# A change to a kernel

A Trainium2 kernel in Tile for eight cores. Each change is traced through the code before it is run; then its result is given, and at the end why.

## The inputs

From the reference program:

~~~python
D_MODEL = 1024
BATCH = 1
SEQ = 1024
DEPTH = 2
N_META = 16
GRID_W = 64
EPS = 1e-6
N_FOURIER_GROUPS = 4
FOURIER_GROUP_DIM = 64
D_FOURIER = N_FOURIER_GROUPS * FOURIER_GROUP_DIM
N_Q_HEADS = 6
N_KV_HEADS = 2
HEAD_DIM = 128
Q_BLOCK = 128
ROPE_THETA = 10000.0
D_ATTN = N_Q_HEADS * HEAD_DIM
D_KV = N_KV_HEADS * HEAD_DIM
D_IN_AB = D_FOURIER + D_ATTN + 2 * D_KV
D_MIX_AB = D_FOURIER + D_ATTN
N_HGRN_HEADS = 8
HGRN_KEY_DIM = 128
HGRN_VAL_DIM = D_MODEL // N_HGRN_HEADS
D_HGRN_F = N_HGRN_HEADS * HGRN_KEY_DIM
D_HGRN_V = N_HGRN_HEADS * HGRN_VAL_DIM
D_IN_C = 3 * D_HGRN_F + 2 * D_HGRN_V
CHUNK = 64
D_FF = 4 * D_MODEL
N_EVEN = (DEPTH + 1) // 2
N_ODD = DEPTH // 2
kernel_name = 'hybrid_fourier_gqa_hgrn2_encoder'
_drawn_inputs = setup_float32
def setup_float32(seed: int = 0) -> dict:
    key = jax.random.key(0)
    ks = jax.random.split(key, 16)
    nrm = lambda k, shape, fan_in: jax.random.normal(k, shape, jnp.float32) * (fan_in ** -0.5)
    gain = lambda k, shape: 1.0 + 0.02 * jax.random.normal(k, shape, jnp.float32)
    return {
        'x': jax.random.normal(ks[0], (BATCH, SEQ, D_MODEL), jnp.float32),
        'meta_tokens': jax.random.normal(ks[1], (N_META, D_MODEL), jnp.float32),
        'mix_norm_gain': gain(ks[2], (DEPTH, D_MODEL)),
        'ab_w_in': nrm(ks[3], (N_EVEN, D_MODEL, D_IN_AB), D_MODEL),
        'ab_q_gain': gain(ks[4], (N_EVEN, HEAD_DIM)),
        'ab_k_gain': gain(ks[5], (N_EVEN, HEAD_DIM)),
        'ab_w_out': nrm(ks[6], (N_EVEN, D_MIX_AB, D_MODEL), D_MIX_AB),
        'c_w_in': nrm(ks[7], (N_ODD, D_MODEL, D_IN_C), D_MODEL),
        'c_lb_logits': 0.5 * jax.random.normal(ks[8], (DEPTH, 2, D_HGRN_F), jnp.float32),
        'c_o_gain': gain(ks[9], (N_ODD, D_HGRN_V)),
        'c_w_out': nrm(ks[10], (N_ODD, D_HGRN_V, D_MODEL), D_HGRN_V),
        'mlp_norm_gain': gain(ks[11], (DEPTH, D_MODEL)),
        'mlp_w1': nrm(ks[12], (DEPTH, D_MODEL, D_FF), D_MODEL),
        'mlp_w2': nrm(ks[13], (DEPTH, D_FF, D_MODEL), D_FF),
        'final_norm_gain': gain(ks[14], (D_MODEL,)),
    }
def setup_float32(seed=0):
    import zlib
    import numpy as np
    out = dict(_drawn_inputs(seed))
    spreads = {}
    factors = {'mix_norm_gain': 4.12,
     'ab_q_gain': 8.0,
     'ab_k_gain': 8.0,
     'c_lb_logits': 3.766,
     'c_o_gain': 22.396,
     'final_norm_gain': 8.235,
     'mlp_norm_gain': 5.954}
    for name, (base, spread) in spreads.items():
        noise = np.random.default_rng([zlib.crc32(name.encode()), seed]).standard_normal(out[name].shape)
        drawn = base * np.exp(spread * noise) if base else spread * noise
        out[name] = __import__('jax').numpy.asarray(drawn.astype(out[name].dtype))
    for name, factor in factors.items():
        out[name] = (out[name] * factor).astype(out[name].dtype)
    return out
def setup_inputs():
    return {k: jnp.asarray(v).astype(jnp.bfloat16) for k, v in setup_float32(0).items()}
~~~

## The kernel

This version passes the check below. Parts that the changes do not touch are left out, as marked.

~~~python
import numpy as np
import concourse.bass as bass
from concourse import mybir
BF = mybir.dt.bfloat16
FH = mybir.dt.float16
F32 = mybir.dt.float32
U8 = mybir.dt.uint8
AF = mybir.ActivationFunctionType
ALU = mybir.AluOpType
MESH = ("core_a", "core_b", "hbm")
GROUP = [list(range(8))]
EPS = 1e-6
LO, HI = -44.0, 80.0
def input_shard_spec():
    return {
        "x": (None, MESH, None),
        "c_lb_logits": (None, None, MESH),
        "c_o_gain": (None, MESH),
    }
def _dft():
    L = 1040
    glob = np.concatenate([16 + np.arange(1024), np.arange(16)])
    out = np.zeros((8, 128, 9, 260), np.float64)
    for c in range(8):
        tq = np.concatenate([16 + 128 * c + np.arange(128), 2 * c + np.arange(2)])
        ang = 2 * np.pi * ((glob[:, None] * tq[None, :]) % L) / L
        m = np.concatenate([np.cos(ang), np.sin(ang)], 1) / np.sqrt(L)
        for r in range(8):
            out[c, :, r] = m[r * 128:(r + 1) * 128]
        out[c, :16, 8] = m[1024:]
    return out.reshape(8, 128, 9 * 260).astype(np.float16)
def _dft64():
    a = 2 * np.pi * np.outer(np.arange(64), np.arange(64)) / 64
    z = np.zeros((2, 128, 128))
    for j in range(2):
        s = slice(64 * j, 64 * j + 64)
        z[0, s, s] = np.cos(a) / 8
        z[1, s, s] = -np.sin(a) / 8
    return z.astype(np.float16)
def _rope():
    inv = 10000.0 ** (-np.arange(32) / 32.0)
    n = np.arange(1024)
    ang = np.concatenate([(n // 64)[:, None] * inv, (n % 64)[:, None] * inv], -1)
    out = np.zeros((8, 128, 2, 146), np.float32)
    out[:, :, 0, 128:] = 1.0
# ... lines 46 to 52 left out
def _scan_tables():
    M = np.zeros((2, 128, 896))
    IK = np.zeros((2, 128, 512))
    ME = np.zeros((2, 128, 128))
    mask = np.zeros((128, 5, 128))
    rng = np.arange(128)
    for d in range(2):
        def put(col, lo, hi, sign=1.0):
            if hi >= lo:
                M[d, lo:hi + 1, col] += sign
        def pairs(h):
            for b in range(0, 128, 2 * h):
                for i in range(h):
                    yield (b + h - 1, b + i, b + h + i) if d == 0 else (b + h - 1, b + h + i, b + i)
        def put_pair(kc, qc, m, s, t):
            if d == 0:
                put(kc, s + 1, m)
                put(qc, m + 1, t)
            else:
                put(kc, m + 1, s - 1)
                put(qc, t, m)
            IK[d, s, kc] = -1
        L = LAY[d]
# ... lines 76 to 112 left out
LAY = [
# ... lines 114 to 116 left out
class InOrder:
    on = False
    def __init__(self, tc, engine):
        self.tc, self.engine, self.prev = tc, engine, None
    def __getattr__(self, name):
        fn = getattr(self.engine, name)
        def call(*args, **kwargs):
            inst = fn(*args, **kwargs)
            if name not in ("dma_start", "preload_act_table_set"):
                if InOrder.on and self.prev is not None:
                    self.tc.add_manual_dep(inst.ins, self.prev.ins.name,
                                           mybir.DependencyInfo(mybir.DependencyClass.NoSync, mybir.DependencyReason.DATA),
                                           reason="program order")
                self.prev = inst
            return inst
        return call
def kernel(tc, ins, outs):
# ... lines 134 to 146 left out
    def w3(name, i):
        return ins[name][i]
    gates_on = []
    def load(out, in_):
        dma = sp.dma_start(out=out, in_=in_)
        for trig in gates_on:
            tc.add_manual_dep(dma.ins, trig.ins.name,
                              mybir.DependencyInfo(mybir.DependencyClass.Sync, mybir.DependencyReason.DATA),
                              reason="weights queue behind the exchange")
    InOrder.on = True
    import contextlib
    with contextlib.ExitStack() as st:
# ... lines 159 to 162 left out
        xt = ap.tile([128, 1024], BF, name="xt")
        sp.dma_start(out=xt[:], in_=ins["x"][0])
        rowa = ap.tile([16, 128], BF, name="rowa")
        act.dma_start(out=rowa[:], in_=ins["mix_norm_gain"].rearrange("l (k p) -> (l k) p", p=128))
        idb = cp.tile([128, 128], BF, name="idb")
# ... lines 168 to 170 left out
        mt = ap.tile([18, 1024], BF, name="mt")
# ... lines 172 to 174 left out
        wkvu = wp.tile([128, 8, 768], BF, name="wkvu", tag="w")
        sp.dma_start(out=wkvu[:, :, 0:256], in_=wi[:, :, 1024:1280])
        rope = cp.tile([128, 2, 146], F32, name="rope")
        sp.dma_start(out=rope[:], in_=rope_c[bass.ds(pid, 1)].rearrange("o p (a f) -> p (o a) f", a=2))
        rowb = ap.tile([23, 128], BF, name="rowb")
# ... lines 180 to 184 left out
        wq = wp.tile([128, 8, 768], BF, name="wq", tag="w")
# ... lines 186 to 189 left out
        idh = cp.tile([128, 256], FH, name="idh")
        sp.dma_start(out=idh[:], in_=id_c[:, :])
        ones = cp.tile([128, 128], BF, name="ones")
        dve.memset(ones[:], 1.0)
        onec = cp.tile([128, 2], FH, name="onec")
        dve.memset(onec[:], 1.0)
        epst = cp.tile([128, 1], F32, name="epst")
        dve.memset(epst[:], EPS)
        hT = cp.tile([128, 8, 130], F32, name="hT")
        hm = cp.tile([128, 8, 130], BF, name="hm")
        hsq = cp.tile([128, 8, 130], BF, name="hsq")
        gv = cp.tile([128, 39], F32, name="gv")
        def rstd(dst, ssq, n, parts=128):
            act.activation(dst, ssq, AF.Ln, bias=epst[0:parts], scale=1.0 / n)
            act.activation(dst, dst, AF.Exp, scale=-0.5)
        def norm_dmajor(src, dst, g0, n, work, psum, tag, sq=None):
            sq = sq if sq is not None else work.tile([128, 8, n], BF, name="sq", tag="sq")
            ss = psum.tile([128, n], F32, name="ss", tag=tag)
            for hh in range(2):
                act.activation(sq[:, 4 * hh:4 * hh + 4, :], src[:, 4 * hh:4 * hh + 4, :], AF.Square)
            for k in range(8):
                pe.matmul(ss[:], lhsT=ones[:], rhs=sq[:, k, :], start=(k == 0), stop=(k == 7))
            rstd(ss[:], ss[:], 1024.0)
            for k in range(8):
                dve.scalar_tensor_tensor(out=dst[:, k, :], in0=src[:, k, :], scalar=gv[:, g0 + k:g0 + k + 1],
                                         in1=ss[:], op0=ALU.mult, op1=ALU.mult)
        def hold_after(tile, rhs, n):
            for _ in range(n):
                last = pe.prev
                mm = pe.matmul(tile, lhsT=ones[:], rhs=rhs, start=True, stop=True, skip_group_check=True)
                tc.add_manual_dep(mm.ins, last.ins.name,
                                  mybir.DependencyInfo(mybir.DependencyClass.NoSync, mybir.DependencyReason.DATA),
                                  reason="idle matmuls come last")
        def load_mlp(l):
# ... lines 224 to 226 left out
            for j in range(4):
                t = wp.tile([128, 8, 1024], BF, name="w1", tag="w")
# ... lines 229 to 232 left out
            for j in range(4):
                t = wp.tile([128, 8, 1024], BF, name="w2", tag="w")
# ... lines 235 to 237 left out
            return w1, w2
        def resid_gain(dst, src, y, m0, mn, g0, hg, sq, act_gains=True):
            sl = slice(m0, m0 + mn)
            n = y.shape[-1]
            dve.tensor_tensor(dst[:, sl, 0:n], src[:, sl, 0:n], y[:], op=ALU.add)
            for m in range(m0, m0 + mn):
                if m % 2 and act_gains:
                    act.activation(hg[:, m, :], dst[:, m, 0:n], AF.Copy, scale=gv[:, g0 + m:g0 + m + 1])
                else:
                    dve.tensor_scalar(hg[:, m, :], dst[:, m, 0:n], gv[:, g0 + m:g0 + m + 1], None, op0=ALU.mult)
            act.activation(sq[:, sl, :], dst[:, sl, 0:n], AF.Square)
        def mlp_up(w1, hg, sq, mid, n, work, psum):
            rs = work.tile([128, n], F32, name="rs", tag="rs")
            m0 = 0
            while m0 < 32:
                mn = min(3, 32 - m0)
                z = psum.tile([128, mn, n], F32, name="zm", tag="zm")
# ... lines 255 to 259 left out
                if m0 == 0:
                    ss = psum.tile([128, n], F32, name="ss", tag="zm")
                    for k in range(8):
                        pe.matmul(ss[:], lhsT=ones[:], rhs=sq[:, k, :], start=(k == 0), stop=(k == 7))
                    rstd(rs[:], ss[:], 1024.0)
                rl = work.tile([128, mn, n], F32, name="relu", tag="relu")
                dve.scalar_tensor_tensor(out=rl[:], in0=z[:], scalar=0.0, in1=rs[:].unsqueeze(1).to_broadcast([128, mn, n]),
                                         op0=ALU.max, op1=ALU.mult)
                done = act.activation(mid[:, m0:m0 + mn, :], rl[:], AF.Square)
                m0 += mn
            return done
        with s0:
            wk2 = s0.enter_context(tc.sbuf_pool(name="l0w", bufs=2))
            dft = ap.tile([128, 9, 260], FH, name="dft")
            c64 = ap.tile([128, 2, 128], FH, name="c64")
            mine = ap.tile([128, 768], FH, name="mine")
            every = ap.tile([128, 8, 768], FH, name="every")
            mkt = ap.tile([128, 2, 16], FH, name="mkt")
            mvu = ap.tile([128, 512], FH, name="mvu")
            pool.memset(mvu[:], 0.0)
            Pb = [ap.tile([128, 1152], FH, name="P%d" % i) for i in range(2)]
            for t in Pb:
                pool.memset(t[:, 1024:1152], 0.0)
            qT = ap.tile([128, 6, 130], FH, name="qT")
            mixT = ap.tile([128, 8, 130], BF, name="mixT")
            hn = ap.tile([128, 8, 146], FH, name="hn")
            tab = ap.tile([128, 4, 146], F32, name="tab")
            st8 = ap.tile([128, 4], F32, name="st8")
            sth = ap.tile([128, 2], F32, name="sth")
            dgx = ap.tile([128, 2, 128], FH, name="dgx")
            with tc.psum_pool(name="psA2", bufs=2) as ps2, tc.psum_pool(name="psA", bufs=1) as ps:
                def bank(tag):
                    return (ps if tag in ("ob", "mo") else ps2).tile([128, 1024 if tag == "s" else 512], F32, name="b_" + tag, tag=tag)
                def hold(n):
                    for _ in range(n):
                        pe.matmul(idle[:, 0:128], lhsT=ones[:], rhs=ones[:], start=True, stop=True, skip_group_check=True)
                idle = bank("s")
                hold(28)
                junk = wk2.tile([128, 1024], BF, name="junk0", tag="junk0")
                dve.scalar_tensor_tensor(out=junk[:, 0:512], in0=xt[:, 0:512], scalar=1.0, in1=xt[:, 0:512], op0=ALU.mult, op1=ALU.mult,
                                         accum_out=sth[:, 0:1])
                act.activation(junk[:, 512:1024], xt[:, 512:1024], AF.Square, accum_out=sth[:, 1:2])
                dve.tensor_tensor(st8[:, 0:1], sth[:, 0:1], sth[:, 1:2], op=ALU.add)
                tpa = ps.tile([128, 1024], BF, name="tpa", tag="mo")
                pe.transpose(tpa[:, 0:16], rowa[:], idb[0:16, 0:16])
                dve.tensor_copy(gv[:, 0:16], tpa[:, 0:16])
                for i, n in enumerate((128, 18)):
                    if i == 1:
                        junk = wk2.tile([128, 1024], BF, name="junk1", tag="junk0")
                        act.activation(junk[0:18], mt[:], AF.Square, accum_out=st8[0:18, 2:3])
                    rstd(st8[0:n, 2 * i + 1:2 * i + 2], st8[0:n, 2 * i:2 * i + 1], 1024.0, n)
                    dve.tensor_scalar(dgx[0:n, i, 0:n], idb[0:n, 0:n], st8[0:n, 2 * i + 1:2 * i + 2], None, op0=ALU.mult)
                def spread(t4, k0, i):
                    src, n, o = ((xt, 128, 0), (mt, 18, 128))[i]
                    for k in range(k0, min(k0 + 3, 8)):
                        o_ = 146 * (k - k0) + o
                        pe.matmul(t4[:, o_:o_ + n], lhsT=src[:, k * 128:k * 128 + 128], rhs=dgx[0:n, i, 0:n],
                                  start=True, stop=True, skip_group_check=True)
                def gained(t4, k0):
                    for k in range(k0, min(k0 + 3, 8)):
                        z = t4[:, 146 * (k - k0):146 * (k - k0) + 146]
                        if k in (2, 4, 7):
                            act.activation(hn[:, k, :], z, AF.Copy, scale=gv[:, k:k + 1])
                        else:
                            dve.tensor_scalar(hn[:, k, :], z, gv[:, k:k + 1], None, op0=ALU.mult)
                t4 = [bank(t) for t in ("t", "t", "ob")]
                hold(10)
                for i in range(2):
                    for j in range(3):
                        spread(t4[j], 3 * j, i)
                    if i == 0:
                        hold(4)
                for j in range(3):
                    gained(t4[j], 3 * j)
                def rope_norm(z, nh, n, a, dst, bk="ob", fill=lambda: None, mid=lambda: None):
                    sq = wk2.tile([128, nh, n], BF, name="sq2", tag="sq2")
                    act.activation(sq[:], z, AF.Square)
                    fill()
                    ss = bank(bk)[:, 0:nh * n].rearrange("p (h n) -> p h n", h=nh)
                    pe.matmul(ss[:], lhsT=ones[:], rhs=sq[:], start=True, stop=True)
                    rstd(ss[:], ss[:], 128.0)
                    t1 = wk2.tile([128, nh, n], F32, name="t1", tag="t1")
                    sw = wk2.tile([128, nh, n], F32, name="sw", tag="sw")
                    c_b = tab[:, 2 * a, 0:n].unsqueeze(1).to_broadcast([128, nh, n])
                    s_b = tab[:, 2 * a + 1, 0:n].unsqueeze(1).to_broadcast([128, nh, n])
                    dve.tensor_tensor(t1[:], z, c_b, op=ALU.mult)
                    mid()
                    dve.tensor_tensor(sw[0:64], z[64:128], s_b[64:128], op=ALU.mult)
                    dve.tensor_tensor(sw[64:128], z[0:64], s_b[0:64], op=ALU.mult)
                    (dve if a else pool).tensor_tensor(t1[:], t1[:], sw[:], op=ALU.add)
                    def last():
                        for (d, sl) in dst:
                            dve.tensor_tensor(d, t1[:, :, sl], ss[:, :, sl], op=ALU.mult)
                    return last
                def fourier(j):
                    fa = bank("t")[:, 0:260]
                    for r in range(9):
                        u = every[:, r, 512 + 128 * j:640 + 128 * j] if r < 8 else mvu[:, 256 + 128 * j:384 + 128 * j]
                        pe.matmul(fa, lhsT=u, rhs=dft[:, r, :],
                                  start=(r == 0), stop=(r == 8))
                    fs = wk2.tile([128, 260], BF, name="fs", tag="fs")
                    act.copy(fs[:], fa)
                    return fs
                def fourier_end(j, fs, o0):
                    fy = obt[:, o0:o0 + 130]
                    pe.matmul(fy, lhsT=c64[:, 0, :], rhs=fs[:, 0:130], start=True, stop=False, skip_group_check=True)
                    pe.matmul(fy, lhsT=c64[:, 1, :], rhs=fs[:, 130:260], start=False, stop=True, skip_group_check=True)
                    act.copy(mixT[:, j, :], fy)
                def meta_values():
                    mv = bank("ob")
                    for k in range(8):
                        pe.matmul(mv[0:16], lhsT=hn[:, k, 130:146], rhs=wkvu[:, k, 256:768], start=(k == 0), stop=(k == 7))
                    return mv
                def raw_transposes(hh, tag="t"):
                    t4 = (ps2 if tag == "t" else ps).tile([128, 1024], BF, name="t4r", tag=tag)
                    for k in range(4):
                        kk = 4 * hh + k
                        pe.transpose(t4[:, 130 * k:130 * k + 128], xt[:, kk * 128:kk * 128 + 128], idb[:])
                        pe.transpose(t4[:, 130 * k + 128:130 * k + 130], mt[0:2, kk * 128:kk * 128 + 128], idb[0:2, 0:2])
                    act.copy(hT[:, 4 * hh:4 * hh + 4, :].rearrange("p k t -> p (k t)"), t4[:, 0:520])
                tpb = ps.tile([128, 1024], BF, name="tpb", tag="mo")
                pe.transpose(tpb[:, 0:23], rowb[:], idb[0:23, 0:23])
                dve.tensor_copy(gv[:, 16:39], tpb[:, 0:23])
                for a in (1, 0):
                    for i in range(2):
                        (dve if a else pool).tensor_scalar(tab[:, 2 * a + i, :], rope[:, i, :], gv[:, 32 + a:33 + a], None, op0=ALU.mult)
                kv_exchange = contextlib.ExitStack()
                cc = kv_exchange.enter_context(tc.collective(replica_groups=GROUP, shared_outs=[every[:]], sems=2))
                r0, r1 = cc.sems
                zk = bank("s")[:, 0:292].rearrange("p (h t) -> p h t", h=2)
                for k in range(8):
                    hold(2)
                    for h in range(2):
                        pe.matmul(zk[:, h, :], lhsT=wkvu[:, k, 128 * h:128 * h + 128], rhs=hn[:, k, :],
                                  start=(k == 0 and h == 0), stop=(k == 7), skip_group_check=True)
                rope_norm(zk, 2, 146, 1, [(mine[:, 0:256].rearrange("p (h t) -> p h t", h=2), slice(0, 128)),
                                             (mkt[:], slice(130, 146))], fill=lambda: raw_transposes(0))()
                i1 = cc.remote_dma_broadcast_einops(every[:, :, 0:256], mine[:, 0:256], remote_sem=r1,
                                                    repeat="R p f -> S p R f")
                def queries(g):
                    zq = bank("ts"[1 - g])[:, 0:390].rearrange("p (h t) -> p h t", h=3)
                    for h in range(3):
                        c0 = (3 * g + h) * 128
                        for k in range(8):
                            pe.matmul(zq[:, h, :], lhsT=wq[:, k, c0:c0 + 128], rhs=hn[:, k, 0:130],
                                      start=(k == 0), stop=(k == 7))
                    return zq
                zq0 = queries(0)
                vu = bank("s")[:, 0:512]
                def project_vu(k0, k1):
                    for k in range(k0, k1):
                        pe.matmul(vu, lhsT=hn[:, k, 0:128], rhs=wkvu[:, k, 256:768], start=(k == 0), stop=(k == 7))
                rope_norm(zq0, 3, 130, 0, [(qT[:, 0:3, :], slice(0, 130))], fill=lambda: project_vu(0, 2))()
                project_vu(2, 8)
                vu_copied = act.copy(mine[:, 256:768], vu)
                i0 = cc.remote_dma_broadcast_einops(every[:, :, 256:768], mine[:, 256:768], remote_sem=r0,
                                                    repeat="R p f -> S p R f")
                wo = wp.tile([128, 8, 1024], BF, name="wo", tag="w")
# ... lines 418 to 423 left out
                SC = float(128 ** -0.5)
                qm = ap.tile([128, 2, 32], FH, name="qm")
                pool.memset(qm[:], 0.0)
                def meta_queries():
                    for g in range(2):
                        pool.tensor_copy(qm[:, g, 0:6].rearrange("p (h t) -> p h t", h=3), qT[:, 3 * g:3 * g + 3, 128:130])
                def q_parts(c):
                    if c < 6:
                        return [(c // 3, qT[:, c, 0:128], 0, 128)]
                    return [(g, qm[:, g, :], 32 * g, 32) for g in range(2)]
                mo = bank("mo")
                mmeta = mo[:, 0:112].rearrange("p (c t) -> p c t", c=7)
                mxm = ap.tile([128, 7], F32, name="mxm")
                mx = ap.tile([128, 7], F32, name="mx")
                nb = ap.tile([128, 7], F32, name="nb")
                ls = ap.tile([128, 7, 4], F32, name="ls")
                def meta_scores(c0, c1):
                    for c in range(c0, c1):
                        for (g, q, p0, n) in q_parts(c):
                            pe.matmul(mmeta[p0:p0 + n, c, :], lhsT=q, rhs=mkt[:, g, :], start=True, stop=True, skip_group_check=True)
                    n = 128 if c0 < 6 else 64
                    dve.reduce_max(mxm[0:n, c0:c1], mmeta[0:n, c0:c1, :], axis=mybir.AxisListType.X)
                def scores(c):
                    s_ = bank("s")
                    for (g, q, p0, n) in q_parts(c):
                        for hf in range(2):
                            pe.matmul(s_[p0:p0 + n, 512 * hf:512 * hf + 512], lhsT=q,
                                      rhs=every[:, 4 * hf:4 * hf + 4, 128 * g:128 * g + 128], start=True, stop=True)
                    return s_
                def rowmax(c, s_):
                    np_ = 128 if c < 6 else 64
                    dve.reduce_max(mx[0:np_, c:c + 1], s_[0:np_, :], axis=mybir.AxisListType.X)
                    dve.tensor_scalar(nb[0:np_, c:c + 1], mx[0:np_, c:c + 1], mxm[0:np_, c:c + 1], -SC, op0=ALU.max, op1=ALU.mult)
                def probs(c, s_):
                    np_ = 128 if c < 6 else 64
                    P = Pb[POS[c] % 2]
                    act.activation(P[0:np_, 0:1024], s_[0:np_, :], AF.Exp, scale=SC, bias=nb[0:np_, c:c + 1], accum_out=ls[0:np_, c, 0:1])
                    act.activation(P[0:np_, 1024:1040], mmeta[0:np_, c, :], AF.Exp, scale=SC, bias=nb[0:np_, c:c + 1],
                                   accum_out=ls[0:np_, c, 1:2])
                    return P
                def diag(c):
                    n = 128 if c < 6 else 64
                    dve.tensor_tensor(ls[0:n, c, 2:3], ls[0:n, c, 0:1], ls[0:n, c, 1:2], op=ALU.add)
                    dve.reciprocal(ls[0:n, c, 3:4], ls[0:n, c, 2:3])
                    dg = wk2.tile([128, 128], FH, name="dg", tag="dg")
                    dve.tensor_scalar(dg[0:n, 0:n], idh[0:n, 0:n], ls[0:n, c, 3:4], None, op0=ALU.mult)
                    return dg
                ORDER = [0, 1, 2, 6, 3, 4, 5]
                POS = {c: i for i, c in enumerate(ORDER)}
                def transposes(c, P, dg):
                    n = 128 if c < 6 else 64
                    ts = []
                    for r0 in (0, 4):
                        t = bank("t").rearrange("p (r t) -> p r t", r=4)
                        for _ in range(6 if r0 == 0 and 1 <= POS[c] < 4 else 0):
                            pe.matmul(t[:, 0, :], lhsT=ones[:], rhs=ones[:], start=True, stop=True)
                        ts.append(t)
                        for r in range(4):
                            k0 = (r0 + r) * 128
                            pe.matmul(t[:, r, 0:n], lhsT=P[0:n, k0:k0 + 128], rhs=dg[0:n, 0:n], start=True, stop=True)
                    tm = mo[:, 128 + 128 * (POS[c] % 2):128 + 128 * (POS[c] % 2) + n]
                    pe.matmul(tm, lhsT=P[0:n, 1024:1152], rhs=dg[0:n, 0:n], start=True, stop=True, skip_group_check=True)
                    return ts + [tm]
                def values(c, PT):
                    for g in ([c // 3] if c < 6 else [0, 1]):
                        o0 = 128 * (POS[c] % 4) + (0 if c < 6 else 6 * g)
                        o = yb[:, 512:640] if POS[c] == 6 else obt[:, o0:o0 + (128 if c < 6 else 6)]
                        sl = slice(0, 128) if c < 6 else slice(32 * g, 32 * g + 6)
                        for r in range(9):
                            vv = every[:, r, 256 + 128 * g:384 + 128 * g] if r < 8 else mvu[:, 128 * g:128 * g + 128]
                            pe.matmul(o, lhsT=vv, rhs=PT[:, r, sl], start=(r == 0), stop=(r == 8),
                                      skip_group_check=True)
                def mixed(c):
                    o = yb[:, 512:640] if POS[c] == 6 else obt[:, 128 * (POS[c] % 4):128 * (POS[c] % 4) + 128]
                    if c < 6:
                        act.copy(mixT[:, 2 + c, 0:128], o)
                    else:
                        act.copy(mixT[:, 2:8, 128:130], o[:, 0:12].rearrange("p (h t) -> p h t", h=6))
                def out_proj(ks, pieces, ks0=None):
                    for k in ks:
                        for (m0, mn, y) in pieces:
                            for m in range(mn):
                                pe.matmul(y[:, m, :], lhsT=wo[:, k, (m0 + m) * 128:(m0 + m) * 128 + 128], rhs=mixT[:, k, :],
                                          start=(k == ks0 and m == 0), stop=(k == 7), skip_group_check=True)
                Ss, Ps, PTs, dgs = {}, {}, {}, {}
                at = dict(enumerate(ORDER))
                zq1 = queries(1)
                InOrder.on = False
                cc.wait_inc(r1, i1, acquire=[every[:, :, 0:256]])
                InOrder.on = True
                meta_scores(0, 3)
                def first_scores():
                    Ss[0] = scores(at[0])
                q1_last = rope_norm(zq1, 3, 130, 0, [(qT[:, 3:6, :], slice(0, 130))], bk="t", fill=first_scores,
                                    mid=lambda: rowmax(at[0], Ss[0]))
                q1_last()
                Ss[1] = scores(at[1])
                raw_transposes(1, "ob")
                meta_queries()
                InOrder.on = False
                cc.wait_inc(r0, i0, acquire=[every[:, :, 256:768]])
                kv_exchange.close()
                InOrder.on = True
                for i in range(0, 9):
                    if i in at:
                        Ps[i] = probs(at[i], Ss.pop(i))
                    if i + 1 in at:
                        rowmax(at[i + 1], Ss[i + 1])
                    if i == 1:
                        act.copy(mvu[0:16], mv[0:16])
                        obt = bank("ob")
                    if i == 0:
                        mv = meta_values()
                        meta_scores(3, 6)
                        meta_scores(6, 7)
                    if i in (3, 5):
                        fourier_end(int(i == 5), fs, 382 if i < 5 else 0)
                    if i in (2, 4):
                        fs = fourier(int(i == 4))
                    if i == 7:
                        yb = bank("s")
                        yB = [(6, 2, yb[:, 0:260].rearrange("p (m t) -> p m t", m=2))]
                        out_proj((0, 2, 3), yB, 0)
                    if i - 1 in at:
                        n = 128 if at[i - 1] < 6 else 64
                        ta, tb, tm = transposes(at[i - 1], Ps.pop(i - 1), dgs.pop(i - 1))
                        PT = PTs[i - 1] = wk2.tile([128, 9, 128], FH, name="PT", tag="PT")
                        act.copy(PT[:, 0:4, 0:n], ta[:, :, 0:n])
                        act.copy(PT[:, 8, 0:n], tm)
                        dve.tensor_copy(PT[:, 4:8, 0:n], tb[:, :, 0:n])
                    if i - 3 in at:
                        mixed(at[i - 3])
                    if i in at:
                        dgs[i] = diag(at[i])
                    if i + 2 in at:
                        Ss[i + 2] = scores(at[i + 2])
                    if i == 6:
                        ya = bank("s")
                        yA = [(3 * j, 3, ya[:, 512 * j:512 * j + 390].rearrange("p (m t) -> p m t", m=3)) for j in range(2)]
                        out_proj((0, 2, 3), yA, 0)
                    if i == 7:
                        out_proj((1, 4), yA + yB)
                    if i == 8:
                        out_proj((5,), yA + yB)
                    if i - 2 in at:
                        values(at[i - 2], PTs.pop(i - 2))
                out_proj((6,), yA + yB)
                mixed(at[6])
                out_proj((7,), yA + yB)
                InOrder.on = False
                for (m0, mn, y) in yA + yB:
                    resid_gain(hT, hT, y, m0, mn, 16, hm, hsq)
        w1, w2 = load_mlp(0)
        with contextlib.ExitStack() as s0:
            mp = s0.enter_context(tc.sbuf_pool(name="m0", bufs=1, reuse_waits="tile"))
            mw = s0.enter_context(tc.sbuf_pool(name="m0w", bufs=3, reuse_waits="tile"))
            mid = mp.tile([128, 32, 130], BF, name="mid")
            hn1h = [cp.tile([128, 4, 130], FH, name="hn1%d" % h) for h in range(2)]
            with tc.psum_pool(name="psD1", bufs=1, reuse_waits="tile") as ps1, tc.psum_pool(name="psD", bufs=3, reuse_waits="tile") as ps:
                up_done = mlp_up(w1, hm, hsq, mid, 130, mw, ps)
                gates_on[:] = [up_done]
                cw = cp.tile([128, 8, 4, 128], BF, name="cw")
                cwv = w3("c_w_in", 0).rearrange("(k p) (s c) -> p k s c", p=128, s=5)
                for i in range(4):
                    load(out=cw[:, :, i, :], in_=cwv[:, :, i, bass.ds(pid * 128, 128)])
                scan_me = cp.tile([128, 256], FH, name="scan_me")
                load(out=scan_me[:], in_=scan_c[:, 2816:3072])
                MEt = [scan_me[:, 0:128], scan_me[:, 128:256]]
                lg = cp.tile([128, 2, 256], BF, name="lg")
                load(out=lg[:], in_=ins["c_lb_logits"].rearrange("l d c -> l (d c)").partition_broadcast(128))
                ys = [(m0, mn, ps1.tile([128, mn, 130], F32, name="y2", tag="y%d" % m0)) for m0, mn in ((0, 3), (3, 3), (6, 2))]
                def down(k, m0, mn, y):
                    for m in range(mn):
                        c0 = (m0 + m) * 128
                        pe.matmul(y[:, m, :], lhsT=w2[k // 8][:, k % 8, c0:c0 + 128], rhs=mid[:, k, :],
                                  start=(k == 0 and m == 0), stop=(k == 31), skip_group_check=True)
                for k in range(26):
                    for piece in ys:
                        down(k, *piece)
                hg1 = mp.tile([128, 8, 130], F32, name="hg1")
                ss = ps1.tile([128, 130], F32, name="ss1", tag="ss1")
                for (m0, mn, y) in ys:
                    for k in range(26, 32):
                        down(k, m0, mn, y)
                    resid_gain(hT, hT, y, m0, mn, 8, hg1, hsq, act_gains=False)
                for k in range(8):
                    pe.matmul(ss[:], lhsT=ones[:], rhs=hsq[:, k, :], start=(k == 0), stop=(k == 7))
                rstd(ss[:], ss[:], 1024.0)
                for h in range(2):
                    hn1_done = dve.tensor_tensor(hn1h[h][:], hg1[:, 4 * h:4 * h + 4, :],
                                      ss[:].unsqueeze(1).to_broadcast([128, 4, 130]), op=ALU.mult)
                hold1 = ps1.tile([128, 512], F32, name="hold1", tag="hold1")
                hold_after(hold1[:], hsq[:, 0:4, 0:128], 30)
        s1 = contextlib.ExitStack()
        ap = s1.enter_context(tc.sbuf_pool(name="l1", bufs=1, reuse_waits="tile"))
        wk = s1.enter_context(tc.sbuf_pool(name="l1w", bufs=2, reuse_waits="tile"))
        we = s1.enter_context(tc.sbuf_pool(name="l1e", bufs=3, reuse_waits="tile"))
        recv = cp.tile([128, 8, 128], BF, name="recv")
        oT = ap.tile([128, 8, 128], BF, name="oTn")
        lbb = ap.tile([128, 256], F32, name="lbb")
        oml = ap.tile([128, 4], F32, name="oml")
        AT = [ap.tile([128, 2, 128], BF, name="AT%d" % i) for i in range(2)]
        for a in AT:
            pool.memset(a[:], 0.0)
        evs = [ap.tile([128, 8, 520], FH, name="ev%d" % h) for h in range(2)]
# ... lines 629 to 635 left out
        def bound(dst, a, b, tmp):
            first = dve.tensor_tensor(dst, a, b, op=ALU.subtract)
            tc.add_manual_dep(first.ins, hn1_done.ins.name,
                              mybir.DependencyInfo(mybir.DependencyClass.NoSync, mybir.DependencyReason.DATA),
                              reason="behind the exchange's operands")
            dve.tensor_scalar(dst, dst, LO, -LO, op0=ALU.max, op1=ALU.min)
            act.activation(tmp, dst, AF.Exp)
            act.activation(tmp, tmp, AF.Ln, bias=1.0)
        dd = wk.tile([128, 256], F32, name="dd", tag="zc")
# ... lines 645 to 649 left out
        cwg = cp.tile([128, 8, 128], BF, name="cwg")
        load(out=cwg[:], in_=cwv[:, :, 4, bass.ds(pid * 128, 128)])
        scan = cp.tile([128, 2816], FH, name="scan")
# ... lines 653 to 655 left out
        mask = cp.tile([128, 5, 128], U8, name="mask")
        load(out=mask[:], in_=mask_c.rearrange("p (a t) -> p a t", a=5))
        wco = wp.tile([128, 8, 1024], BF, name="wco", tag="w")
# ... lines 659 to 662 left out
        qs = [ap.tile([128, 1024], BF, name="qs%d" % d) for d in range(2)]
        gs = ap.tile([128, 1024], BF, name="gs")
        vt = ap.tile([128, 8, 128], BF, name="vt")
        vm = ap.tile([16, 128], BF, name="vm")
        gt = ap.tile([128, 8, 3, 256], FH, name="gt")
        gm = ap.tile([16, 2, 128], FH, name="gm")
        Ut = ap.tile([128, 8, 128], F32, name="Ut")
        dec = ap.tile([128, 8, 2], F32, name="dec")
        Sb = ap.tile([128, 2, 8, 128], BF, name="Sb")
        S = ap.tile([128, 2, 128], F32, name="S")
        hmeta = ap.tile([128, 8, 8, 2], FH, name="hmeta")
        kw = dict(skip_group_check=True)
        idp, idn = idh[:, 0:128], idh[:, 128:256]
        with contextlib.ExitStack() as sps:
            ps2 = sps.enter_context(tc.psum_pool(name="psF2", bufs=2, reuse_waits="tile"))
            ps = sps.enter_context(tc.psum_pool(name="psF", bufs=1, reuse_waits="tile"))
            def silu_mm(s, hf, k0, k1, z=None):
                z = z or ps.tile([128, 4, 128], F32, name="zp", tag="p%d" % hf)
                for k in range(k0, k1):
                    pe.matmul(z[:], lhsT=cw[:, k, s, :] if s < 4 else cwg[:, k, :], rhs=evk[k // 4][:, 4 * hf:4 * hf + 4, k % 4, 0:128], start=(k == 0), stop=(k == 7))
                return z
            def silu(z, hf, dsts):
                zf = z.rearrange("p r t -> p (r t)")
                e = wk.tile([128, 512], F32, name="se", tag="e")
                dve.tensor_scalar(e[:], zf, LO, None, op0=ALU.max)
                act.activation(e[:], e[:], AF.Exp, scale=-1.0)
                act.activation(e[:], e[:], AF.Ln, bias=1.0)
                act.activation(e[:], e[:], AF.Exp, scale=-1.0)
                def last():
                    for dst, sc in dsts:
                        o = dst[:, 512 * hf:512 * hf + 512]
                        if sc is None:
                            dve.tensor_tensor(o, zf, e[:], op=ALU.mult)
                        else:
                            dve.scalar_tensor_tensor(out=o, in0=zf, scalar=sc, in1=e[:], op0=ALU.mult, op1=ALU.mult)
# ... lines 698 to 701 left out
            ZS = {}
            def gate_dims(c):
                return (128, 256, gt[:, c, 0, :], gt[:, c, 2, :]) if c >= 0 else (16, 128, gm[:, 0, :], gm[:, 1, :])
            def project(c):
                n, w, _, _ = gate_dims(c)
                zt = ps2.tile([128, 512], F32, name="zt", tag="at")
# ... lines 708 to 712 left out
                zc, e, l2 = (wk.tile([128, 256], F32, name=t, tag=t) for t in ("zc", "ze", "l2"))
                ZS[c] = zc, e, l2
                dve.tensor_scalar(zc[0:n, 0:w], zt[0:n, 0:w], LO, HI, op0=ALU.max, op1=ALU.min)
                act.activation(e[0:n, 0:w], zc[0:n, 0:w], AF.Exp, scale=-1.0)
                act.copy(vt[:, c, :] if c >= 0 else vm[:], zt[0:n, w:w + 128])
            def gates_mid(c):
                n, w, g, lk = gate_dims(c)
                zc, e, l2 = ZS[c]
                pool.tensor_tensor(l2[0:n, 0:w], e[0:n, 0:w], lbb[0:n, 0:w], op=ALU.mult)
                act.activation(e[0:n, 0:w], e[0:n, 0:w], AF.Ln, bias=1.0)
                act.activation(l2[0:n, 0:w], l2[0:n, 0:w], AF.Ln, bias=1.0)
            def gates_end(c):
                n, w, g, lk = gate_dims(c)
                zc, e, l2 = ZS.pop(c)
                dve.tensor_tensor(g, l2[0:n, 0:w], e[0:n, 0:w], op=ALU.subtract)
                pool.tensor_tensor(lk, zc[0:n, 0:w], e[0:n, 0:w], op=ALU.add)
                if c >= 0:
                    dve.tensor_scalar(gt[:, c, 1, :], g, -20.0, None, op0=ALU.max)
            def ends(c):
                n, w, g, lk = gate_dims(c)
                dirs = [0] if c < 0 else [1] if c == 7 else [0, 1]
                X = ps2.tile([128, 1024], F32, name="yu", tag="X")
# ... lines 735 to 742 left out
                ke = wk.tile([128, 256], BF, name="ke", tag="ke")
# ... lines 744 to 758 left out
            def advance(d, c, U):
                dve.scalar_tensor_tensor(out=S[:, d, :], in0=S[:, d, :], scalar=dec[:, c, d:d + 1],
                                         in1=U, op0=ALU.mult, op1=ALU.add)
            def decays(c):
                E = we.tile([128, 2, 896], BF, name="E", tag="E")
                for d in range(2):
                    L = LAY[d]
                    X = ps2.tile([128, 1024], F32, name="X", tag="X")
# ... lines 767 to 791 left out
            def scores(c, E):
                at = ps2.tile([128, 2, 2, 128], F32, name="at", tag="at")
                if c % 2:
                    PB[c // 2] = ps.tile([128, 512], F32, name="pb", tag="p%d" % (c // 2 % 2))
                o0 = 256 + 128 * (c % 2)
                x16 = PB[c // 2][:, o0:o0 + 128]
                for d in range(2):
                    L = LAY[d]
                    Ed = E[:, d]
                    kb = L["Kb"]
                    t8 = Ed[:, L["T", 8]:L["T", 8] + 128]
                    if ("T", 16) in L:
                        t16 = Ed[:, L["T", 16]:L["T", 16] + 128]
                        mm = pe.matmul(x16, lhsT=t16, rhs=t16, start=True, stop=True, **kw)
                        if val_last:
                            tc.add_manual_dep(mm.ins, val_last[0].ins.name,
                                              mybir.DependencyInfo(mybir.DependencyClass.NoSync, mybir.DependencyReason.DATA),
                                              reason="a bank's sums end before another start in it")
                    pe.matmul(at[:, d, 0, :], lhsT=t8, rhs=t8, start=True, stop=True, **kw)
                    pe.matmul(at[:, d, 1, :], lhsT=Ed[:, kb:kb + 128], rhs=Ed[:, 768:896], start=True, stop=True, **kw)
                    for h in (64, 32, 16):
                        if ("T", h) in L:
                            continue
                        for b in range(64 // h):
                            s0, t0 = (2 * h * b, 2 * h * b + h) if d == 0 else (2 * h * b + h, 2 * h * b)
                            ko, qo = L["K", h] + h * b, L["Q", h] + h * b
                            pe.matmul(at[s0:s0 + h, d, 0, t0:t0 + h], lhsT=Ed[:, ko:ko + h],
                                      rhs=Ed[:, qo:qo + h], start=True, stop=True, **kw)
                A = AT[c % 2]
                for a in (1, 0):
                    dve.copy_predicated(A[:], mask[:, a:4:2, :], at[:, :, a, :])
                dve.copy_predicated(A[:, 1, :], mask[:, 4, :], x16)
            def values(c, E):
                oc = PB[c // 2][:, 128 * (c % 2):128 * (c % 2) + 128]
                for d in range(2):
                    if d == 0 or c < 7:
                        pe.matmul(oc, lhsT=Sb[:, d, c, :], rhs=E[:, d, 640:768], start=(d == 0), stop=False, **kw)
                for d in range(2):
                    mm = pe.matmul(oc, lhsT=vt[:, c, :], rhs=AT[c % 2][:, d, :], start=False, stop=(d == 1), **kw)
                val_last[:] = [mm]
            def squares(j):
                sq = wk.tile([128, 256], BF, name="osq", tag="osq")
                act.activation(sq[:], PB[j][:, 0:256], AF.Square)
                ot = wk.tile([128, 256], F32, name="ot", tag="ot")
                dve.scalar_tensor_tensor(out=ot[:], in0=PB[j][:, 0:256], scalar=gv[:, 34:35],
                                         in1=gs[:, 256 * j:256 * j + 256], op0=ALU.mult, op1=ALU.mult)
                return sq, ot
            def finish(j, sq, ot):
                ss = ps2.tile([128, 512], F32, name="oss", tag="at")[:, 0:256] if j == 0 else PB[j][:, 256:512]
                pe.matmul(ss, lhsT=ones[:], rhs=sq[:], start=True, stop=True, **kw)
                rstd(ss, ss, 128.0)
                dve.tensor_tensor(oT[:, 2 * j:2 * j + 2, :].rearrange("p r t -> p (r t)"), ot[:], ss, op=ALU.mult)
# ... lines 844 to 846 left out
            for i in range(11):
                if i == 10:
                    E = decays(7)
                if i in (0, 3, 9, 10):
                    j = {0: 0, 3: 1, 9: 0, 10: 1}[i]
                    if i == 0:
                        zq = [silu_mm(0, hf, 0, 4) for hf in range(2)]
                        for hf in range(2):
                            silu_mm(0, hf, 4, 8, zq[hf])
                    late[i + 2] = silu(zq[j], j, qd) if i < 9 else silu(silu_mm(4, j, 0, 8), j, [(gs, None)])
                if i < 9:
                    project(order[i])
# ... lines 859 to 868 left out
            for f in late.values():
                f()
            fin_ = None
            for c in range(7, -1, -1):
                Ec = E
                if c > 0:
                    E = decays(c - 1)
# ... lines 876 to 879 left out
                values(c, Ec)
                if fin_ is not None:
                    finish(*fin_)
                    fin_ = None
                if c % 2 == 0:
                    fin_ = (c // 2, *squares(c // 2))
            finish(*fin_)
            hold2 = ps2.tile([128, 1024], F32, name="hold2", tag="X")
            hold_after(hold2[:, 0:512], vt[:, 0:4, :], 8)
        with tc.collective(replica_groups=GROUP, shared_outs=[recv[:]], sems=1) as cc:
            (r0,) = cc.sems
# ... lines 891 to 895 left out
        fg = mp.tile([128, 1024], BF, name="fg")
        sp.dma_start(out=fg[:], in_=ins["final_norm_gain"][:].partition_broadcast(128))
        h1 = mp.tile([128, 8, 128], F32, name="h1")
        hm = mp.tile([128, 8, 128], BF, name="hm1")
        hsq = mp.tile([128, 8, 128], BF, name="hsq1")
        mid = mp.tile([128, 32, 128], BF, name="mid1")
        hh_ = mp.tile([128, 8, 128], BF, name="h1hi")
        hl_ = mp.tile([128, 8, 128], BF, name="h1lo")
        ps = st.enter_context(tc.psum_pool(name="psG", bufs=5, reuse_waits="tile"))
        ps1 = st.enter_context(tc.psum_pool(name="psG1", bufs=1, reuse_waits="tile"))
        for q, (m0, mn) in enumerate(((0, 3), (3, 3), (6, 2))):
            y = ps.tile([128, mn, 128], F32, name="y1", tag="zm")
# ... lines 908 to 911 left out
            resid_gain(h1, hT, y, m0, mn, 24, hm, hsq)
        mlp_up(w1, hm, hsq, mid, 128, mw, ps)
        up_last = pe.prev
        pool.tensor_copy(hh_[:], h1[:])
        pool.tensor_tensor(hl_[:], h1[:], hh_[:], op=ALU.subtract)
        cuts = [(0, 512), (512, 256), (768, 256)]
        yos = [ps1.tile([128, n], F32, name="yo", tag="yo%d" % i) for i, (_, n) in enumerate(cuts)]
        for (c0, n), yo in zip(cuts, yos):
            for k in range(n // 128):
                o = yo[:, 128 * k:128 * k + 128]
                for h, first in ((hh_, k == 0), (hl_, False)):
                    mm = pe.matmul(o, lhsT=h[:, c0 // 128 + k, :], rhs=idb[:], start=first, stop=False, skip_group_check=True)
                    tc.add_manual_dep(mm.ins, up_last.ins.name,
                                      mybir.DependencyInfo(mybir.DependencyClass.NoSync, mybir.DependencyReason.DATA),
                                      reason="behind the up projection")
        ssf = mp.tile([128, 4], F32, name="ssf")
        rsf = mp.tile([128, 1], F32, name="rsf")
        rall = mp.tile([128, 8, 1], F32, name="rall")
        junk = mp.tile([128, 1024], BF, name="junk")
        fins = [mp.tile([128, n], BF, name="fin%d" % i) for i, (_, n) in enumerate(cuts)]
        alls = [mp.tile([128, 8, n], BF, name="allf%d" % i) for i, (_, n) in enumerate(cuts)]
        with tc.collective(replica_groups=GROUP, shared_outs=[rall[:]] + [a[:] for a in alls], sems=4) as cc:
            incs = []
            for i, ((c0, n), yo) in enumerate(zip(cuts, yos)):
                for k in range(32):
                    pe.matmul(yo[:], lhsT=mid[:, k, :], rhs=w2[k // 8][:, k % 8, c0:c0 + n],
                              start=False, stop=(k == 31), skip_group_check=True)
                act.activation(junk[:, c0:c0 + n], yo[:], AF.Square, accum_out=ssf[:, i:i + 1])
# ... lines 940 to 953 left out
        for i, (c0, n) in enumerate(cuts):
            for r0, r1 in ((0, 2), (2, 5), (5, 8)) if i == 0 else ((0, 8),):
                for r in range(r0, r1):
# ... lines 957 to 959 left out
                    else:
                        dve.tensor_scalar(o, o, rall[:, r, :], None, op0=ALU.mult)
                sp.dma_start(out=outv[:, r0:r1, c0:c0 + n], in_=alls[i][:, r0:r1, :])
~~~

## The check

Each version is built for the chip and then run in the instruction-level simulator with its race detector on. The run must end, and the outputs must be finite and agree with the reference within bounds. A version can fail by a data race, a semaphore race, a deadlock, NaN or inf, wrong values, a read of memory that it has not written, or a refusal by the build. The simulator fills memory that was never written with NaN and refuses most reads of bytes that still belong to an earlier tile. Tile gives a tile its slot at its first write; tiles of one tag take their slots in the order in which the code first writes them, while other ready work may be reordered; a deadlock over slots is found when the kernel is built.

## Change 1, to the kernel above

~~~diff
--- before.py
+++ after.py
@@ -518,7 +518,6 @@
                                     mid=lambda: rowmax(at[0], Ss[0]))
                 q1_last()
                 Ss[1] = scores(at[1])
-                raw_transposes(1, "ob")
                 meta_queries()
                 InOrder.on = False
                 cc.wait_inc(r0, i0, acquire=[every[:, :, 256:768]])
@@ -529,11 +528,7 @@
                         Ps[i] = probs(at[i], Ss.pop(i))
                     if i + 1 in at:
                         rowmax(at[i + 1], Ss[i + 1])
-                    if i == 1:
-                        act.copy(mvu[0:16], mv[0:16])
-                        obt = bank("ob")
-                    if i == 0:
-                        mv = meta_values()
+                        raw_transposes(1, "ob")
                         meta_scores(3, 6)
                         meta_scores(6, 7)
                     if i in (3, 5):
@@ -557,6 +552,10 @@
                         dgs[i] = diag(at[i])
                     if i + 2 in at:
                         Ss[i + 2] = scores(at[i + 2])
+                    if i == 1:
+                        mv = meta_values()
+                        act.copy(mvu[0:16], mv[0:16])
+                        obt = bank("ob")
                     if i == 6:
                         ya = bank("s")
                         yA = [(3 * j, 3, ya[:, 512 * j:512 * j + 390].rearrange("p (m t) -> p m t", m=3)) for j in range(2)]
~~~

### Trace

1. The diff, hunk by hunk.
   - Hunk 1 removes `raw_transposes(1, "ob")` after `Ss[1] = scores(at[1])`. It touched PSUM tag `ob`, `xt`, `mt` and `hT[:, 4:8]`.
   - Hunk 2 removes the `if i == 1:` block (`mvu` copy, `obt = bank("ob")`), the `if i == 0:` header and `mv = meta_values()`. It adds `raw_transposes(1, "ob")` at the deeper indent.
   - Hunk 3 adds a new `if i == 1:` block after `Ss[i + 2] = scores(at[i + 2])`, holding `mv = meta_values()`, the `mvu` copy and `obt = bank("ob")`.

2. Hunk 1. Who still fills `hT[:, 4:8]` before `resid_gain(hT, hT, y, ...)`? The moved call does, inside the loop, and `resid_gain` comes after the loop. `xt` and `mt` are still held by `ap`. No read of `hT` lies between the two places, so the removal alone leaves no gap.

3. Hunk 2, indentation. With `if i == 0:` gone, the three lines `raw_transposes(1, "ob")`, `meta_scores(3, 6)` and `meta_scores(6, 7)` stand at the indent of `rowmax(at[i + 1], Ss[i + 1])`, so they belong to `if i + 1 in at:`. `at = dict(enumerate(ORDER))` has keys 0 to 6. The condition holds for i = 0, 1, 2, 3, 4, 5. Each of the three calls therefore runs six times, not once.

4. Do the repeated `meta_scores` spoil values? They write the same products into `mmeta` columns 3 to 6 and the same maxima into `mxm`. At i = 0 they precede the first use: `rowmax(at[3])`, c = 6, comes at i = 2, and `meta_queries()` filled `qm` before the loop. `probs` reads `mmeta` for c = 3..6 from i = 3 on, with Tile ordering each rewrite against it. `rowmax` at i = 0 needs only `mxm` column 1, from `meta_scores(0, 3)`. Values hold.

5. Hunk 3, `mvu`. `meta_values()` now runs at i = 1, and `act.copy(mvu[0:16], mv[0:16])` follows it. The first readers are `fourier(0)` and `values(at[0], ...)`, both at i = 2. The rows 16 to 127 come from `pool.memset(mvu[:], 0.0)`. `mv` is defined before its use in the same block, and the read precedes nothing too early.

6. Slots of tag `ob`. `bank` takes `ob` from `ps`, whose pool has `bufs=1`, and `raw_transposes` with tag `"ob"` also takes from `ps`. Thus there is one slot for every `ob` tile. First writes by loop trip:
   - i = 0: `t4r`, filled by `pe.transpose`, released after `act.copy(hT...)`.
   - i = 1: another `t4r`; later in that trip `mv`, released after the `mvu` copy. `obt = bank("ob")` has only a name here.
   - i = 2: another `t4r`, then `values(at[0], ...)` at the end of the trip writes `obt[:, 0:128]`, which is the first write of `obt`; it now takes the slot.
   - i = 3: `raw_transposes(1, "ob")` asks for another `t4r`.

7. Can the i = 3 `t4r` obtain the slot? `obt` is released only after all its accesses. Those still to come at i = 3 are `fourier_end(0, fs, 382)`, writing `fy = obt[:, o0:o0 + 130]`, `mixed(at[0])`, reading it, and `values(at[1], ...)`. Further ones follow: `fourier_end(1, fs, 0)` at i = 5, and `values` and `mixed` at later trips. So the first `pe.transpose` of trip 3 must wait for accesses that the code writes after it.

8. Might the scheduler move those accesses ahead of the transposes? `InOrder.on = True` is set just before `for i in range(0, 9):`, and the class adds a dependency from each instruction to `self.prev` on that engine. The construction of `pe` is left out, yet `last = pe.prev` in `hold_after` shows that it is such a wrapper. `fourier_end`'s matmuls and `values` are thus behind the waiting transposes on `pe`. The edges close a cycle: trip-3 transposes wait for the release of `obt`; the release waits for `fourier_end` and `values`; these wait in PE program order for the transposes.

9. Is there an escape, such as `obt` being a second tile or a spare slot? `obt` is assigned only at i = 1, and `values` and `mixed` use that name for POS 0 to 5. `ps` has one buffer for `ob`. Nothing else frees it. The cycle stands on every schedule.

10. Remaining places. The i = 0 to 2 trips resolve, since each earlier `ob` tile has its last reader before the next first write. Tags `t` and `s` keep their sequence. No new operand is illegal: the transposes and copies are the same instructions as before, repeated.

11. Weighing: the repeated `meta_scores` are wasteful yet harmless, and the moved `mvu` write still precedes its readers. The single `ob` slot asked for again at i = 3 while `obt` is live is certain and is met while the kernel is built. The forecast is a deadlock over slots.

Verdict before the run: it deadlocks (chance of passing: 3 in 100).

### Result

The version deadlocked.

~~~text
concourse.bass_interp.DeadlockException: Deadlock detected!
Tile t4r_597 (needed by I-598, InstMatmult from kernel.py::124) is waiting for a slot of tag 'ob' of pool 'psA' (bufs=1); all of that tag's slots are held by b_ob_522.
Tile w2_956 (needed by I-957, InstDMACopy from kernel.py::151) is waiting for a slot of tag 'w' of pool 'weights' (bufs=6); all of that tag's slots are held by w1_939, w1_942, w1_945, w1_948, w2_951, wo_371.
If the tiles on a line above must be live at the same time, raise bufs= for their tag or give some of them another tag.
Core 0, ins I-599, InstMatmult from kernel.py::124 deadlocked waiting for instruction I-598, InstMatmult from kernel.py::124 to start in instruction I-599
Core 0, ins I-600, InstMatmult from kernel.py::124 deadlocked waiting for instruction I-598, InstMatmult from kernel.py::124 to start in instruction I-600
Core 0, ins I-602, InstMatmult from kernel.py::124 deadlocked waiting for instruction I-598, InstMatmult from kernels/tile_own_a
~~~

## Trying a fix

Steps 3 and 6 to 8 found this fault: t4r_597, wanted by I-598, is the trip-3 transpose tile, and b_ob_522, holding the only `ob` slot of `psA`, is `obt`. The repair restores the lost `if i == 0:` header, so the moved call runs once.

~~~diff
--- before.py
+++ after.py
@@ -529,4 +529,5 @@
                     if i + 1 in at:
                         rowmax(at[i + 1], Ss[i + 1])
+                    if i == 0:
                         raw_transposes(1, "ob")
                         meta_scores(3, 6)
~~~

The `ob` tiles in the loop become one `t4r` at i = 0, `mv` at i = 1 and `obt`, first written by `values` at i = 2; each earlier tile has its last reader first. The `mvu` copy still precedes `fourier(0)` and `values`. The wait of w2_956 for a `w` slot should vanish once `out_proj` can finish with `wo`. A fault hidden in the later place of `meta_values` is the remaining risk, and it looks small. Chance of passing: 93 in 100.

The patched version passed the check.

The run confirms that with the `if i == 0:` header the kernel passes, though it was not run on a chip. The patch cures the fault: `raw_transposes(1, "ob")` and the two `meta_scores` calls run once. It adds no order and gives up no intended part of the change: the transposes stay in trip 0, `meta_values` in trip 1. Neither move was tested alone, and no other printed line needs mending.

## Why change 1 failed

The rule comes from the code and the check's slot rule: a one-slot tag cannot serve a new tile while an enforced program order, here the `InOrder` edges on `pe`, puts the old tile's remaining accesses behind the new tile's first write. Before the change, the single call of `raw_transposes(1, "ob")` stood ahead of the loop, and `obt` was the last `ob` tile, so nothing asked for the slot while `obt` was live.

On a chip. The build stops while the instructions are being ordered, so no program exists and nothing reaches a chip.

The trace in hindsight. The forecast was right. Steps 3 and 6 to 8 decided it, and they hold. Step 8 inferred the left-out construction of `pe` from `last = pe.prev`; the `InstMatmult` waits from `kernel.py::124` support it. The message also answers step 9's question of a spare slot.

Step 5's claim that the later `mvu` write still precedes its readers is borne out by the patched version, which keeps that place. Step 4's claim that the repeated `meta_scores` leave the values intact was never run, since the patched version calls them once. No second fault showed.

To carry over. When an edit removes an `if` header inside a loop, count how often each line left behind now runs. For each tag, check that no later trip first writes a new tile while every slot of the tag is held by a tile that still has accesses ordered after that first write.
